# Mixer attention: both token tiles of a head group transposed in one step, DMA-transposed heads split earlier, and new issue-order marks on the scalar engine; one regrouping of precomputed weight sums

A Trainium2 kernel in Tile, reviewed for correctness before it was run.

## The reference

~~~python
import jax, jax.numpy as jnp
from jax import lax
import numpy as np
D_MODEL = 1024
BATCH = 1
SEQ = 256
DEPTH = 2
N_HEADS = 16
HEAD_DIM = 64
ATTN_DIM = N_HEADS * HEAD_DIM
ROT_DIM = HEAD_DIM // 4
ROPE_THETA = 500000.0
D_FF = 2816
FFN_RESIDUAL_WEIGHT = 0.5
N_A_LAYERS = DEPTH // 2
N_B_LAYERS = DEPTH - N_A_LAYERS
DILATION_PAIRS = ((128, 1), (512, 4), (2048, 16))
MOBA_BLOCK = 256
MOBA_TOPK = 3
MOBA_Q_CHUNK = 32
RMS_EPS = 1e-6
kernel_name = 'hybrid_dilated_moba_yoco'
def rmsnorm(x, g):
    xf = x.astype(jnp.float32)
    y = xf * lax.rsqrt(jnp.mean(xf * xf, axis=-1, keepdims=True) + RMS_EPS)
    return (y * g.astype(jnp.float32)).astype(x.dtype)
def swiglu(h, w_gate, w_up, w_down):
    return (jax.nn.silu(h @ w_gate) * (h @ w_up)) @ w_down
def partial_rotary(t, pos):
    half = ROT_DIM // 2
    inv_freq = ROPE_THETA ** (-jnp.arange(half, dtype=jnp.float32) / half)
    ang = pos.astype(jnp.float32)[:, None] * inv_freq[None, :]
    cos, sin = jnp.cos(ang), jnp.sin(ang)
    tf = t.astype(jnp.float32)
    x1, x2 = tf[..., :half], tf[..., half:ROT_DIM]
    out = jnp.concatenate([x1 * cos - x2 * sin, x1 * sin + x2 * cos, tf[..., ROT_DIM:]], axis=-1)
    return out.astype(t.dtype)
def dilated_branch(q, k, v, window, dil):
    B, H, S, Dh = q.shape
    blk = window // dil
    span = blk * dil
    s_pad = -(-S // span) * span
    L = s_pad // dil
    nb = L // blk
    def to_sub(t):
        t = jnp.pad(t, ((0, 0), (0, 0), (0, s_pad - S), (0, 0)))
        t = t.reshape(B, H, L, dil, Dh).transpose(0, 1, 3, 2, 4)
        return t.reshape(B, H, dil, nb, blk, Dh)
    qs, ks, vs = to_sub(q), to_sub(k), to_sub(v)
    def with_prev(t):
        prev = jnp.pad(t, ((0, 0), (0, 0), (0, 0), (1, 0), (0, 0), (0, 0)))[:, :, :, :-1]
        return jnp.concatenate([prev, t], axis=4)
    kk, vv = with_prev(ks), with_prev(vs)
    s = jnp.einsum('bhrnqd,bhrnkd->bhrnqk', qs, kk).astype(jnp.float32) * (HEAD_DIM ** -0.5)
    qi = jnp.arange(blk)[:, None]
    kj = jnp.arange(2 * blk)[None, :]
    diff = blk + qi - kj
    band = (diff >= 0) & (diff <= blk)
    has_prev = (jnp.arange(nb)[:, None, None] > 0) | (kj[None] >= blk)
    mask = band[None] & has_prev
    s = jnp.where(mask, s, -jnp.inf)
    m = jnp.max(s, axis=-1, keepdims=True)
    p = jnp.exp(s - m)
    l = jnp.sum(p, axis=-1, keepdims=True)
    o = jnp.einsum('bhrnqk,bhrnkd->bhrnqd', (p / l).astype(v.dtype), vv)
    lse = m + jnp.log(l)
    def from_sub(t):
        X = t.shape[-1]
        t = t.reshape(B, H, dil, L, X).transpose(0, 1, 3, 2, 4).reshape(B, H, s_pad, X)
        return t[:, :, :S]
    return from_sub(o), from_sub(lse)[..., 0]
def mixer_a(h, w_qkv, w_o, pos):
    B, S, _ = h.shape
    qkv = (h @ w_qkv).reshape(B, S, 3, N_HEADS, HEAD_DIM).transpose(2, 0, 3, 1, 4)
    q, k, v = partial_rotary(qkv[0], pos), partial_rotary(qkv[1], pos), qkv[2]
    outs, lses = [], []
    for window, dil in DILATION_PAIRS:
        o_i, lse_i = dilated_branch(q, k, v, window, dil)
        outs.append(o_i)
        lses.append(lse_i)
    wts = jax.nn.softmax(jnp.stack(lses, axis=0), axis=0)
    o = jnp.sum(wts[..., None] * jnp.stack(outs, axis=0).astype(jnp.float32), axis=0).astype(h.dtype)
    return o.transpose(0, 2, 1, 3).reshape(B, S, ATTN_DIM) @ w_o
def shared_kv(h_stream, kv_norm, kv_w, pos):
    B, S, _ = h_stream.shape
    hn = rmsnorm(h_stream, kv_norm)
    kv = (hn @ kv_w).reshape(B, S, 2, N_HEADS, HEAD_DIM).transpose(2, 0, 3, 1, 4)
    k, v = partial_rotary(kv[0], pos), kv[1]
    s_pad = -(-S // MOBA_BLOCK) * MOBA_BLOCK
    pad = ((0, 0), (0, 0), (0, s_pad - S), (0, 0))
    k_pad, v_pad = jnp.pad(k, pad), jnp.pad(v, pad)
    nb = s_pad // MOBA_BLOCK
    k_mean = jnp.mean(k_pad.reshape(B, N_HEADS, nb, MOBA_BLOCK, HEAD_DIM).astype(jnp.float32), axis=3)
    return k_pad, v_pad, k_mean.astype(k.dtype)
def mixer_b(h, w_q, w_o, k_pad, v_pad, k_mean, pos):
    B, S, _ = h.shape
    q = (h @ w_q).reshape(B, S, N_HEADS, HEAD_DIM).transpose(0, 2, 1, 3)
    q = partial_rotary(q, pos)
    nb = k_mean.shape[2]
    ksel = min(MOBA_TOPK, nb)
    k_blocks = k_pad.reshape(B, N_HEADS, nb, MOBA_BLOCK, HEAD_DIM)
    v_blocks = v_pad.reshape(B, N_HEADS, nb, MOBA_BLOCK, HEAD_DIM)
    n_chunks = S // MOBA_Q_CHUNK
    q_chunks = q.reshape(B, N_HEADS, n_chunks, MOBA_Q_CHUNK, HEAD_DIM).transpose(2, 0, 1, 3, 4)
    gather = jax.vmap(jax.vmap(lambda blocks, idx: blocks[idx]))
    scale = HEAD_DIM ** -0.5
    def chunk_attend(args):
        c, qc = args
        t = c * MOBA_Q_CHUNK + jnp.arange(MOBA_Q_CHUNK)
        own = (c * MOBA_Q_CHUNK) // MOBA_BLOCK
        gate = jnp.einsum('bhqd,bhnd->bhqn', qc, k_mean).astype(jnp.float32)
        gate = jnp.where(jnp.arange(nb) < own, gate, -jnp.inf)
        _, sel = lax.top_k(gate, ksel)
        valid = sel < own
        k_s = gather(k_blocks, sel)
        v_s = gather(v_blocks, sel)
        s_sel = jnp.einsum('bhqd,bhqnkd->bhqnk', qc, k_s).astype(jnp.float32) * scale
        s_sel = jnp.where(valid[..., None], s_sel, -jnp.inf).reshape(B, N_HEADS, MOBA_Q_CHUNK, ksel * MOBA_BLOCK)
        k_o = lax.dynamic_slice_in_dim(k_pad, own * MOBA_BLOCK, MOBA_BLOCK, axis=2)
        v_o = lax.dynamic_slice_in_dim(v_pad, own * MOBA_BLOCK, MOBA_BLOCK, axis=2)
        s_own = jnp.einsum('bhqd,bhkd->bhqk', qc, k_o).astype(jnp.float32) * scale
        causal = (own * MOBA_BLOCK + jnp.arange(MOBA_BLOCK))[None, :] <= t[:, None]
        s_own = jnp.where(causal, s_own, -jnp.inf)
        p = jax.nn.softmax(jnp.concatenate([s_sel, s_own], axis=-1), axis=-1).astype(qc.dtype)
        p_sel = p[..., :ksel * MOBA_BLOCK].reshape(B, N_HEADS, MOBA_Q_CHUNK, ksel, MOBA_BLOCK)
        p_own = p[..., ksel * MOBA_BLOCK:]
        return (jnp.einsum('bhqnk,bhqnkd->bhqd', p_sel, v_s)
                + jnp.einsum('bhqk,bhkd->bhqd', p_own, v_o))
    out = lax.map(chunk_attend, (jnp.arange(n_chunks), q_chunks))
    out = out.transpose(1, 0, 3, 2, 4).reshape(B, S, ATTN_DIM)
    return out @ w_o
def setup_inputs(seed: int = 0) -> dict:
    key = jax.random.key(seed)
    ks = jax.random.split(key, 18)
    f32 = jnp.float32
    def w(k, shape, fan_in):
        return jax.random.normal(k, shape, f32) * (fan_in ** -0.5)
    def gain(k, shape):
        return 1.0 + 0.02 * jax.random.normal(k, shape, f32)
    return {
        'x': jax.random.normal(ks[0], (BATCH, SEQ, D_MODEL), f32),
        'ffn1_norm': gain(ks[1], (DEPTH, D_MODEL)),
        'ffn1_w_gate': w(ks[2], (DEPTH, D_MODEL, D_FF), D_MODEL),
        'ffn1_w_up': w(ks[3], (DEPTH, D_MODEL, D_FF), D_MODEL),
        'ffn1_w_down': w(ks[4], (DEPTH, D_FF, D_MODEL), D_FF),
        'mix_norm': gain(ks[5], (DEPTH, D_MODEL)),
        'ffn2_norm': gain(ks[6], (DEPTH, D_MODEL)),
        'ffn2_w_gate': w(ks[7], (DEPTH, D_MODEL, D_FF), D_MODEL),
        'ffn2_w_up': w(ks[8], (DEPTH, D_MODEL, D_FF), D_MODEL),
        'ffn2_w_down': w(ks[9], (DEPTH, D_FF, D_MODEL), D_FF),
        'a_w_qkv': w(ks[10], (N_A_LAYERS, D_MODEL, 3 * ATTN_DIM), D_MODEL),
        'a_w_o': w(ks[11], (N_A_LAYERS, ATTN_DIM, D_MODEL), ATTN_DIM),
        'kv_norm': gain(ks[12], (D_MODEL,)),
        'kv_w': w(ks[13], (D_MODEL, 2 * ATTN_DIM), D_MODEL),
        'b_w_q': w(ks[14], (N_B_LAYERS, D_MODEL, ATTN_DIM), D_MODEL),
        'b_w_o': w(ks[15], (N_B_LAYERS, ATTN_DIM, D_MODEL), ATTN_DIM),
        'final_norm': gain(ks[16], (D_MODEL,)),
    }
def reference(x, ffn1_norm, ffn1_w_gate, ffn1_w_up, ffn1_w_down, mix_norm,
              ffn2_norm, ffn2_w_gate, ffn2_w_up, ffn2_w_down, a_w_qkv, a_w_o,
              kv_norm, kv_w, b_w_q, b_w_o, final_norm):
    pos = jnp.arange(x.shape[1], dtype=jnp.int32)
    h = x
    shared = None
    for layer in range(DEPTH):
        h = h + FFN_RESIDUAL_WEIGHT * swiglu(rmsnorm(h, ffn1_norm[layer]),
                                             ffn1_w_gate[layer], ffn1_w_up[layer], ffn1_w_down[layer])
        hn = rmsnorm(h, mix_norm[layer])
        if layer < N_A_LAYERS:
            h = h + mixer_a(hn, a_w_qkv[layer], a_w_o[layer], pos)
        else:
            j = layer - N_A_LAYERS
            h = h + mixer_b(hn, b_w_q[j], b_w_o[j], shared[0], shared[1], shared[2], pos)
        h = h + FFN_RESIDUAL_WEIGHT * swiglu(rmsnorm(h, ffn2_norm[layer]),
                                             ffn2_w_gate[layer], ffn2_w_up[layer], ffn2_w_down[layer])
        if layer == N_A_LAYERS - 1:
            shared = shared_kv(h, kv_norm, kv_w, pos)
    return rmsnorm(h, final_norm)
_drawn_inputs = setup_inputs
def setup_inputs(seed=0):
    import zlib
    import numpy as np
    out = dict(_drawn_inputs(seed))
    spreads = {}
    factors = {'ffn1_norm': 4.464,
     'mix_norm': 6.527,
     'ffn2_norm': 5.076,
     'kv_norm': 8.0,
     'final_norm': 2.859}
    for name, (base, spread) in spreads.items():
        noise = np.random.default_rng([zlib.crc32(name.encode()), seed]).standard_normal(out[name].shape)
        drawn = base * np.exp(spread * noise) if base else spread * noise
        out[name] = __import__('jax').numpy.asarray(drawn.astype(out[name].dtype))
    for name, factor in factors.items():
        out[name] = (out[name] * factor).astype(out[name].dtype)
    return out
~~~

## The kernel before

This version passed the check below.

Parts that the change does not touch are left out, as marked.

~~~python
from contextlib import ExitStack
import numpy as np
import concourse.bass as bass
import concourse.tile as tile
from concourse import mybir
from concourse.masks import make_identity
from concourse._compat import with_exitstack
F32 = mybir.dt.float32
F32R = mybir.dt.float32r
AF = mybir.ActivationFunctionType
ALU = mybir.AluOpType
P = 128
S = 256
NT = S // P
D = 1024
KD = D // P
F = 2816
KF = F // P
H = 16
DH = 64
HG = 4
NG = H // HG
ROT = 16
HALF = ROT // 2
Q = 32
LEAD = 4
EPS = 1e-6
SCALE = DH ** -0.5
BIG = 1e30
GAINS = [("ffn1_norm", 0), ("mix_norm", 0), ("ffn2_norm", 0), ("kv_norm", None),
         ("ffn1_norm", 1), ("mix_norm", 1), ("ffn2_norm", 1)]
LAST_O = ("o", H // 2 - 1)
GX = len(GAINS) * KD
HOMES = ("mk", "gf", "qk", "qk", "pT", "kx6", "kx4", "kx2", "kx0")
# ... lines 35 to 56 left out
def trunk(ctx: ExitStack, tc: tile.TileContext, a: dict, out: bass.AP):
    nc = tc.nc
    PS = bass.MemoryType.PSUM
    const = ctx.enter_context(tc.tile_pool(name="const", bufs=1))
    rawp = ctx.enter_context(tc.tile_pool(name="rawp", bufs=5))
    wp = ctx.enter_context(tc.tile_pool(name="wp", bufs=7))
    xp = ctx.enter_context(tc.tile_pool(name="xp", bufs=1))
    ap_ = ctx.enter_context(tc.tile_pool(name="ap", bufs=22))
    ep = ctx.enter_context(tc.tile_pool(name="ep", bufs=5))
    pp = ctx.enter_context(tc.tile_pool(name="pp", bufs=2))
    sp = ctx.enter_context(tc.tile_pool(name="sp", bufs=4))
    accp = ctx.enter_context(tc.tile_pool(name="accp", bufs=5, space=PS))
    trp = ctx.enter_context(tc.tile_pool(name="trp", bufs=3, space=PS))
    aside = ctx.enter_context(tc.tile_pool(name="aside", bufs=1, space=bass.MemoryType.DRAM))
    def atile(shape, dt=F32, name="a"):
        return ap_.tile(shape, dt, tag="a", name=name)
    def acc(name):
        return accp.tile([P, 512], F32, tag="acc", name=name)
    def flat(ap):
        return ap.rearrange("p c n -> p (c n)")
    def parts_of(hi, lo, src, scale=1.0, later=None):
        def rest():
            if isinstance(scale, float):
                return first, nc.vector.tensor_sub(lo, src, hi.bitcast(F32))
            return first, nc.vector.scalar_tensor_tensor(lo, src, scale, hi.bitcast(F32), op0=ALU.mult, op1=ALU.subtract)
        first = nc.scalar.activation(hi, src, AF.Copy, scale=scale)
        (later or (lambda call: call()))(rest)
    def etile(name, dt=F32):
        return ep.tile([P, S], dt, tag="e", name=name)
    def trt(name):
        return trp.tile([P, 512], F32, tag="tr", name=name)
    both = const.tile([P, GX + KD * S], F32, name="gains_hT")
    gT, hT = both[:, :GX], both[:, GX:].rearrange("p (k s) -> p k s", s=S)
    def load_x(engine, k, end):
        cols = slice(GX + k * S if k else 0, GX + end * S)
        engine.dma_start(both[:, cols], a["gains_xT"][:, cols])
    early = rawp.tile([P, 2, 2, 512], F32, tag="raw", name="raw_0")
    for i, n in enumerate(("gate", "up")):
        nc.scalar.dma_start(early[:, 0, i, :S], a[f"ffn1_w_{n}"][0][:P, :S])
    load_x(nc.scalar, 1, 2)
    BF16 = mybir.dt.bfloat16
    fill = nc.const_aps.tensor(1.0, [P, 512], BF16)
    busy = trt("busy")
    for i in range(9):
        nc.tensor.matmul(busy, fill[:, :P], fill, start=True, stop=True)
    mean = const.tile([P, 1], F32, name="mean")
    nc.vector.memset(mean, 1.0 / D)
    expo = const.tile([P, 1], F32, name="expo")
    nc.vector.memset(expo, -0.5)
    def table(func, after):
        scrap = sp.tile([P, 1], F32, tag="scrap", name="scrap")
        nc.scalar.activation(scrap, after, func, scale=0.0)
    table(AF.Silu, expo)
    ident = const.tile([P, P], F32, name="ident")
    make_identity(nc, ident)
    blocks_mean = const.tile([P, P], F32, name="blocks_mean")
    same = const.tile([P, Q], F32, name="same")
# ... lines 114 to 119 left out
    rot = const.tile([P, NT, 2, ROT], F32, name="rot")
    def load_mask(i):
        mask = xp.tile([P, 3 * P], F32, tag="mk", name=f"mask_{i}")
        nc.sync.dma_start(mask, a["masks"][i])
        return mask
    marks, loads = {}, []
    def queued(p):
        stack = ExitStack()
        for ins in marks.get(p, ()):
            stack.enter_context(tc.issue_after(ins.ins))
        return stack
    def unit(name, k, n, srcs, behind=()):
        raw = rawp.tile([P, k, n], F32, tag="raw", name=f"raw_{name}")
# ... lines 133 to 136 left out
        for j in range(0, k, 1024 // n):
            kk = min(1024 // n, k - j)
            wh = wp.tile([P, kk, n], F32R, tag="wh", name=f"wh_{name}_{j}")
            wl = wp.tile([P, kk, n], F32R, tag="wl", name=f"wl_{name}_{j}")
# ... lines 141 to 147 left out
    def rows(w, k0, k, c0, n):
        return w[k0 * P:(k0 + k) * P, c0:c0 + n].rearrange("(k p) n -> p k n", p=P)
    def product(accs, xh, xl, ws, first, last):
        for ac, (wh, wl) in zip(accs, ws):
            nc.tensor.matmul(ac, xh, wh, start=first, stop=False)
        for ac, (wh, wl) in zip(accs, ws):
            nc.tensor.matmul(ac, xh, wl, start=False, stop=False)
        for ac, (wh, wl) in zip(accs, ws):
            nc.tensor.matmul(ac, xl, wh, start=False, stop=last)
    def products_t(acs, wss, xs, first, last, between=None):
        for ac, ws in zip(acs, wss):
            for i, ((wh, wl), x) in enumerate(zip(ws, xs)):
# ... lines 160 to 167 left out
    def gain(k, gi, name, tag="x"):
        if tag == "x":
            if k % 2 == 0:
                twos[name] = xp.tile([P, 2, 2, S], F32R, tag=f"xx{k // 2}", name=f"x_{name}_{k}")
            x = twos[name][:, k % 2]
        else:
            x = xp.tile([P, 2, S], F32R, tag=f"{tag}{k}", name=f"x_{name}_{k}")
# ... lines 175 to 179 left out
    class Norm:
        def __init__(self, gi, name):
            self.gi, self.name, self.x, self.late, self.col, self.row = gi, name, [], [], None, None
        def block(self, k):
            self.scale(k)
            self.square(k)
        def scale(self, k):
            self.x.append(gain(k, self.gi, self.name))
        def square(self, k):
            if k % 2:
                self.two_squares(k - 1)
        def two_squares(self, k):
# ... lines 192 to 197 left out
            if k == KD - 2:
                self.ss = sp.tile([P, S], F32, tag="ss", name=f"ss_{self.name}", bufs=1)
                nc.vector.tensor_add(self.ss, self.two[:, 0], self.two[:, 1])
        def finish(self):
# ... lines 202 to 204 left out
            v = sp.tile([P, NT], F32, tag="var", name=f"v_{self.name}")
            marks[self.name] = [nc.vector.tensor_scalar_add(v, ps[:, :NT], EPS)]
            r = sp.tile([P, NT], F32, tag="rms", name=f"c_{self.name}")
            nc.gpsimd.tensor_tensor(r, v, expo.to_broadcast([P, NT]), op=ALU.pow)
            self.col = [r[:, t:t + 1] for t in range(NT)]
        def fold(self):
            turned = etile(f"t_{self.name}")
            nc.vector.transpose(turned, self.ss)
            self.part = sp.tile([P, S // Q], F32, tag="part", name=f"part_{self.name}")
            nc.vector.tensor_reduce(self.part, turned.rearrange("p (c j) -> p c j", j=Q), axis=mybir.AxisListType.X,
                                    op=ALU.add)
        def gather(self):
            ps = trt(f"row_{self.name}")[:, :S // Q]
            nc.tensor.matmul(ps, blocks_mean, self.part, start=True, stop=True)
            v = sp.tile([P, S // Q], F32, tag="vars", name=f"w_{self.name}")
            marks[self.name] = [nc.vector.tensor_scalar_add(v, ps, EPS)]
            self.root = sp.tile([P, S // Q], F32, tag="root", name=f"d_{self.name}")
            nc.gpsimd.tensor_tensor(self.root, v, expo.to_broadcast([P, S // Q]), op=ALU.pow)
        def total(self):
            def small(n):
                return sp.tile([P, S // Q], F32, tag="small", name=f"{n}_{self.name}", bufs=6)
# ... lines 226 to 234 left out
        def rooted(self):
            self.root = sp.tile([P, S // Q], F32, tag="root", name=f"d_{self.name}")
            nc.gpsimd.tensor_tensor(self.root, self.var, expo.to_broadcast([P, S // Q]), op=ALU.pow)
        def columns(self):
            r = sp.tile([P, NT], F32, tag="rms", name=f"c_{self.name}")
# ... lines 240 to 248 left out
        def halved(self):
            half = sp.tile([P, NT], F32, tag="half", name=f"h_{self.name}")
# ... lines 251 to 253 left out
        def spread(self):
            self.row = sp.tile([P, S], F32, tag="row", name=f"r_{self.name}", bufs=1)
# ... lines 256 to 259 left out
    class Agenda:
        def __init__(self):
            self.now, self.calls = 0.0, []
        def after(self, wait, call, *args):
            self.calls.append((self.now + wait, call, args))
            self.calls.sort(key=lambda c: c[0])
        def soon(self, call):
            self.after(0.7, call)
        def run_next(self):
            at, call, args = self.calls.pop(0)
            self.now = max(self.now, at)
            call(*args)
        def run(self, steps):
            for cost in steps:
                if cost is None:
                    self.run_next()
                    continue
                self.now += cost
                while self.calls and self.calls[0][0] <= self.now:
                    self.run_next()
    class Pieces:
        def __init__(self, specs, beside):
            self.specs, self.raws, self.parts, self.rest, self.behind = specs, [], [], [], None
            self.high, self.low = [], []
            self.beside = list(beside)
        def load(self, u):
            while len(self.raws) <= min(u, len(self.specs) - 1):
                name, k, n, srcs = self.specs[len(self.raws)]
                raw = rawp.tile([P, k, n], F32, tag="raw", name=f"raw_{name}")
                for dst, src in srcs:
                    loads.append(nc.sync.dma_start(raw if dst is None else raw[:, :, dst], src))
                self.raws.append(raw)
                for call in self.beside[len(self.raws) - 1:len(self.raws)]:
                    call()
        def split(self, i):
            end = 2 * len(self.specs)
            while len(self.parts) <= min(i, end - 1):
                m = len(self.parts)
                u, j = divmod(m, 2)
                self.load(u + 2)
                name, k, n, _ = self.specs[u]
                k //= 2
                raw = self.raws[u][:, j * k:j * k + k]
                wh, wl = [wp.tile([P, k, n], F32R, tag=tag, name=f"{tag}_{name}_{j}") for tag in ("wh", "wl")]
                with queued((self.behind, "high")):
                    self.high = [nc.scalar.activation(wh, raw, AF.Copy)]
                self.parts.append([(wh[:, r, :], wl[:, r, :]) for r in range(k)])
                self.rest.append(lambda wl=wl, raw=raw, wh=wh: nc.vector.tensor_sub(wl, raw, wh.bitcast(F32)))
                self.lows(m < end - 1)
        def lows(self, left):
            with queued(self.behind):
                while len(self.rest) > left:
                    self.low = [self.rest.pop(0)()]
        def __getitem__(self, i):
            return self.get(i)
        def get(self, i, lead=LEAD):
            self.split(i + lead)
            return self.parts[i]
    def joined(ac, name, s=None):
# ... lines 319 to 331 left out
    def ffn_blocks(name, wg, wu, norm, first=None, beside=(), sums=None, queue=()):
# ... lines 333 to 404 left out
        def opening():
            acs = [[(trt if 2 * i + j < 3 else acc)(f"{name}_{n}{i}") for j, n in enumerate("gu")] for i in range(4)]
            parts = []
            def split(raw, k, cols=slice(0, 512), by=2):
                wh, wl = parts[k]
                for i in range(0, 2, by):
                    nc.scalar.activation(wh[:, i:i + by, cols], raw[:, i:i + by, cols], AF.Copy)
                nc.vector.tensor_sub(wl[:, :, cols], raw[:, :, cols], wh[:, :, cols].bitcast(F32))
            def step(fs, *ks):
                sums = [(i, n) for i in fs for n in range(2)]
                wss = [[(wh[:, n, i * P:(i + 1) * P], wl[:, n, i * P:(i + 1) * P]) for wh, wl in parts[ks[0]:ks[-1] + 1]]
# ... lines 416 to 418 left out
            for k in range(KD):
                if k % 2 == 0:
                    raws = rawp.tile([P, 2, 2, 512], F32, tag="raw", name=f"raw_{k}") if k else early
                raw = raws[:, k % 2]
                parts.append([wp.tile([P, 2, 512], F32R, tag=tag, name=f"{tag}_0_{k}") for tag in ("wh", "wl")])
# ... lines 424 to 477 left out
    def left_sums(pairs, homes):
        sums, halves = {}, []
        assert len(pairs) <= len(homes)
        for i, home in zip(pairs, homes):
            if home in ("wh", "wl"):
                parts = wp.tile([P, 2, 512], F32R, tag=home, name=f"left_{i}")
                sums[i] = (parts[:, 0], parts[:, 1])
            elif home in ("mk", "gf"):
                parts = xp.tile([P, 2, 512], F32R, tag=home, name=f"left_{i}")
                sums[i] = (parts[:, 0], parts[:, 1])
            elif home == "qk":
                if not halves:
                    both = ap_.tile([P, 2, 2, 512], F32R, tag=home, name=f"left_{i}", bufs=2)
# ... lines 491 to 493 left out
            elif home == "pT":
                sums[i] = tuple(pp.tile([P, 512], F32R, tag=home, name=f"left_{i}_{j}") for j in range(2))
            else:
                sums[i] = tuple(xp.tile([P, 512], F32R, tag=f"{home[:2]}{int(home[2]) + j}", name=f"left_{i}_{j}")
# ... lines 498 to 500 left out
    class RightSums:
        def __init__(self, name, w, groups):
            self.kept, self.copies, self.moves = {}, [], []
            rows_of = w.rearrange("(i k p) (c n) -> k c p i n", k=2, p=P, n=512)
            for pairs in groups:
                m, step = len(pairs), max(pairs[-1] - pairs[0], 1)
                home = aside.tile([P, m, 4, 512], F32, tag=f"right_{name}{pairs[0]}", name=f"right_{name}{pairs[0]}")
# ... lines 508 to 520 left out
        def paced(self):
            scrap = sp.tile([P, 1], F32, tag="scrap", name="scrap")
# ... lines 523 to 525 left out
    class MadeSums:
        def __init__(self, name, w, pairs):
            home = aside.tile([P, len(pairs), 4, 512], F32, tag=f"made_{name}", name=f"made_{name}")
# ... lines 529 to 560 left out
    def together(*tables):
# ... lines 562 to 566 left out
        return [lambda f=f: run(f) for f in range(KF // 2)]
    def ffn(name, layer, which, norm, after, first=None, beside=(), homes=HOMES, fast=(), queue=(), kept={}, calls={}, late=()):
        wg, wu, wd = (a[f"ffn{which}_w_{n}"][layer] for n in ("gate", "up", "down"))
        sums = left_sums(fast, homes)
# ... lines 571 to 578 left out
    def quartered(name, w, acts, sums, kept, collected, tail=2):
# ... lines 580 to 582 left out
        begun = set()
        def add(n, ac, x, ws, last=False):
            product([ac], *x, [ws], n not in begun, last)
            begun.add(n)
        def split(n, src):
            k = src.shape[1]
            wh, wl = [wp.tile([P, k, 512], F32R, tag=tag, name=f"{tag}_{name}_{n}") for tag in ("wh", "wl")]
# ... lines 590 to 592 left out
        def load(i):
            raw = rawp.tile([P, 4, 512], F32, tag="raw", name=f"raw_{name}_{i}")
            if i in kept:
                nc.sync.dma_start(raw[:, :2], rows(w, 2 * i, 2, 0, 512))
                nc.sync.dma_start(raw[:, 2], w[(2 * i + 1) * P:(2 * i + 2) * P, 512:])
                right = rawp.tile([P, 4, 512], F32, tag="raw", name=f"raw_{name}_{i}r")
# ... lines 599 to 608 left out
            ac, bd = [xp.tile([P, 2, 512], F32, tag=f"xx{n + j}", name=f"sum_{name}_{i}{('ac', 'bd')[j]}") for j in range(2)]
# ... lines 610 to 637 left out
        for i in range(pairs):
# ... lines 639 to 650 left out
            else:
                held += [(2 * i + k, ws[2 * k:2 * k + 2]) for k in range(2)]
        def close(t, c, cols=slice(0, 512), ac=None, between=None):
            n = quarters[t][c][0] if ac is None else "end"
            whole = quarters[t][c][1] if ac is None else ac
# ... lines 656 to 662 left out
    def down(name, w, acts, sums, kept, cols, norm):
# ... lines 664 to 688 left out
        norm.late += [lambda half=half: turn(1, half) for half in range(2)]
    def down_last(name, w, acts, sums, kept, h, cols, part, after):
        def collected(shared):
            for t in range(NT):
# ... lines 693 to 695 left out
        for t in range(NT):
# ... lines 697 to 706 left out
            after(t)
    def out_t(name, pieces, base, blocks, norm, queue, tail=3):
        accs = [acc(f"ot_{name}_{i}") for i in range(KD // 2)]
        def step(i, k, ws):
            wh, wl = ws
            for j in range(2):
# ... lines 713 to 719 left out
        for k in range(KD - tail):
# ... lines 721 to 724 left out
            for i in range(KD // 2):
                if k == 0 and i == KD // 2 - 1:
                    waiting.append((i, k, ws))
                    continue
                while i == KD // 2 - 1 and waiting:
                    step(*waiting.pop(0))
                    yield 0.72
                step(i, k, ws)
# ... lines 733 to 745 left out
    def rotate(v, t, name):
        n = v.shape[1]
        both_of = sp.tile([P, n, 2, ROT], F32, tag="rot2", name=f"ra_{name}", bufs=2)
# ... lines 749 to 752 left out
    def attention(agenda, operands, mask, name, blocks, idle):
# ... lines 754 to 756 left out
        def scores(pairs):
# ... lines 758 to 769 left out
            for to, (p, i) in zip(ps, heads):
                b, own = p % (HG // 2), owns[i]
                nc.tensor.matmul(to[:, segs[0]], qk[own, 1, b, 0], qk[own, 0, 2 + b, 0], start=False, stop=True)
            for n, (to, (p, i)) in enumerate(zip(ps, heads)):
                nm = sp.tile([P, NT], F32, tag="nm", name=f"nm_{name}{p}_{i}", bufs=8)
                ls = sp.tile([P, NT], F32, tag="ls", name=f"ls_{name}{p}_{i}", bufs=8)
                sm = sms[p, i] = atile([P, 3 * P], name=f"sm_{name}{p}_{i}")
                for t, seg in reversed(list(enumerate(segs))):
                    beside = mask[:, seg]
                    if t == 0:
                        beside = sm[:, seg]
                        nc.vector.tensor_add(beside, to[:, 3 * P:], mask[:, seg])
                    most = nc.vector.tensor_tensor_reduce(sm[:, seg], to[:, seg], beside, scale=-SCALE, scalar=3e38,
                                                          op0=ALU.add, op1=ALU.min, accum_out=nm[:, t:t + 1])
                marks["max", p, i] = [most]
                agenda.after(0.7 + 0.7 * n, soften, sm, nm, ls)
        def soften(sm, nm, ls):
            for t, seg in enumerate(segs):
                nc.scalar.activation(sm[:, seg], sm[:, seg], AF.Exp, bias=nm[:, t:t + 1], scale=-1.0,
                                     accum_out=ls[:, t:t + 1])
            agenda.after(1.3, scale, sm, ls)
        def scale(sm, ls):
            nc.vector.reciprocal(ls, ls)
            for t, seg in enumerate(segs):
                done = nc.gpsimd.tensor_scalar(sm[:, seg], sm[:, seg], ls[:, t:t + 1], None, op0=ALU.mult)
            scaled.append(done)
            with tc.issue_after(done.ins):
                for call in idle.get(len(scaled), ()):
                    call()
        def turned(p, i, n):
            if n == 0:
                trs[p, i] = trt(f"pt_{name}{p}_{i}")
            nc.tensor.transpose(trs[p, i][:, n * P:(n + 1) * P], sms[p, i][:, n * P:(n + 1) * P], ident)
        def turn(p, i, begun=0):
            for n in range(begun, 3):
                turned(p, i, n)
            tr = trs[p, i][:, :3 * P]
            pT = pTs[p, i] = pp.tile([P, 2, 3 * P], F32R, tag="pT", name=f"pT_{name}{p}_{i}")
# ... lines 808 to 811 left out
        def values(p, follow=False):
# ... lines 813 to 818 left out
            for i, ac in enumerate(acs):
                pT = pTs[p, i]
                v0, v1 = [v[:, 2 * b + i] for v in vs]
                products["all", i] = ac, flat(v0), pT[:, 0, :S]
                products["new", i] = ac[:, P:], flat(v1), pT[:, 0, S:]
                products["new low", i] = ac[:DH, P:], v1[:, 0], pT[:, 1, S:]
                products["all low", i] = ac[:DH], v0[:, 0], pT[:, 1, :S]
            order = [("all", 0), ("all", 1), ("new", 0), ("new low", 0), ("all low", 0), ("new low", 1), ("all low", 1),
                     ("new", 1)]
            for n, key in enumerate(order):
                nc.tensor.matmul(*products[key], start=n == 0, stop=key == order[-1])
                if follow and key == ("all low", 0):
                    turned(p + 1, 0, 0)
            if follow:
                turn(p + 1, 0, 1)
                turn(p + 1, 1)
            for own, ac in zip(owns, acs):
                nc.scalar.activation(s[own], ac[DH:], AF.Copy)
            agenda.soon(lambda: close(p, s, acs))
        def values_on(p):
            values(p, True)
        def close(p, s, acs):
            for own, ac in zip(owns, acs):
                nc.vector.tensor_add(s[own], ac[:DH], s[own])
            x = atile([P, 2, S], F32R, name=f"oT_{name}{p}")
            def split():
                parts_of(x[:, 0], x[:, 1], s, later=lambda low: agenda.soon(lambda: marks.update({("o", p): low()})))
            agenda.soon(split)
            agenda.after(1.5, arrived, x)
        def arrived(x):
            blocks.append(x)
            if len(blocks) == KD:
                table(AF.Silu, x[:, 0, 0:1].bitcast(F32))
        return scores, turn, values, values_on
    def mixer(name, segs, plan, wo, mask, after, queue={}, beside=(), idle={}, far={}):
        n = HG * DH
        blocks, heads, qks, vss = [], {}, {}, {}
        turning, fetched = {}, {}
        specs = []
        for i, (norm, x, parts) in enumerate(segs):
            ends = [0]
            for part in parts:
                ends.append(ends[-1] + part[3])
            for k0 in range(0, KD, 4):
                specs.append((f"{''.join(part[0] for part in parts)}{name}{i}_{k0}", 4, ends[-1],
                              [(slice(at, at + c), rows(w, k0, 4, c0, c)) for at, (_, w, c0, c, _) in zip(ends, parts)]))
        base = 2 * len(specs)
        specs += [(f"{name}o_{u}", 2, D, [(None, rows(wo, 2 * u, 2, 0, D))]) for u in range(KD // 2)]
        pieces = Pieces(specs, beside)
        agenda = Agenda()
        def column(norm):
            norm.no_product()
            pieces.behind = norm.name
        slow = segs[0][0].col is None
        for norm in {id(norm): norm for norm, _, _ in segs}.values():
            for i in range(len(norm.late)):
                agenda.after(1.5 + 0.5 * i, lambda norm=norm: norm.late.pop(0)())
            if norm.col is None:
                agenda.after(9.2 if norm is segs[0][0] else 11.5, column, norm)
        scores, turn, values, values_on = attention(agenda, lambda g: (qks[g], vss.get(g)), mask, name, blocks, idle)
        def turns(p):
            for i in range(2):
                turn(p, i)
        def turn_far(kind, g, m, rt, t):
            if t == 0:
                turning[kind, g] = aside.tile([m * n // Q, Q, NT, P], F32, tag=f"far_{name}{kind}{g}",
                                              name=f"far_{name}{kind}{g}")
            to = turning[kind, g]
            part = atile([P, m * n], name=f"far_{name}{kind}{g}_{t}")
            nc.vector.transpose(part, flat(rt))
            for b in range(P // Q):
                own = slice(b * Q, (b + 1) * Q)
                nc.sync.dma_start(to[:, :, t, own].rearrange("c j i -> j c i"),
                                  part[own].rearrange("j (c i) -> j c i", i=Q))
            if t == NT - 1:
                whole = xp.tile([P, 2 * m, S], F32, tag="gf", name=f"near_{name}{kind}{g}")
                nc.sync.dma_start(whole, to.rearrange("(k c) j t i -> (c j) k (t i)", c=P // Q))
                for i in range(m):
                    fetched[kind, g + i] = whole[:, 2 * i:2 * i + 2].rearrange("p k (t i) -> p k t i", i=P)
        def turn_near(g):
            for i, kind in enumerate("qk"):
                if (kind, g) in fetched:
                    parts_of(*[qks[g][:, part, 2 * i:2 * i + 2] for part in range(2)], fetched[kind, g], later=agenda.soon)
        def turn_in(g, t):
            if t == 0:
                qks[g] = ap_.tile([P, 2, 4, NT, P], F32R, tag="qk", name=f"qk_{name}{g}", bufs=2)
            elif g == 0:
                turn_near(g)
            tr = trt(f"qt_{name}{g}_{t}")
            near = [kind for kind in "qk" if (kind, g) not in fetched]
            for i, kind in enumerate(near):
                s = heads[kind, g, t].rearrange("p a b -> p (a b)")
                for k in range(2):
                    at = (2 * i + k) * P
                    nc.tensor.transpose(tr[:, at:at + P], s[:, k * P:(k + 1) * P], ident)
            first = 2 * "qk".index(near[0])
            own = slice(first, first + 2 * len(near))
            parts_of(*[qks[g][:, i, own, t, :] for i in range(2)],
                     tr[:, :2 * len(near) * P].rearrange("p (k n) -> p k n", n=P), later=agenda.soon)
            if t == NT - 1:
                if g > 0:
                    agenda.after(0.7 * (g - 1), turn_near, g)
                for wait, step, p in plan[g]:
                    agenda.after(wait, {"s": scores, "t": turns, "v": values, "vt": values_on}[step], p)
        def behind_maxima(low):
            def call():
                with queued(("max", H // 2 - 2, 1)):
                    low()
            agenda.after(1.5, call)
        def behind_split(call, *args):
            marks["split", name] = pieces.low
            with queued(("split", name)):
                call(*args)
        def evacuate(i, t, norm, ac, parts):
            first = i == 0 and slow
            if first and t == 0:
                pieces.lows(0)
            marks["split", name] = pieces.high if first else []
            r = norm.col[t]
            soon = (lambda call: agenda.soon(lambda: behind_split(call))) if first else agenda.soon
            at, turned = 0, []
            wide = sum(c for kind, _, _, c, _ in parts if kind != "v")
            if wide:
                rt = atile([P, wide // DH, DH], name=f"rt_{name}{i}_{t}")
                with queued(("split", name)):
                    turning_on = nc.scalar.activation(flat(rt), ac[:, :wide], AF.Copy, scale=r)
                if slow and i == 1:
                    marks[pieces.behind, "high"] = [turning_on]
                soon(lambda: rotate(rt, t, f"{name}{i}_{t}"))
                kind, first = parts[0][0], parts[0][4]
                if (kind, first) in far:
                    skip, m = far[kind, first]
                    agenda.after(1.4, turn_far, kind, first + skip, m, rt[:, skip * HG:(skip + m) * HG], t)
            for kind, _, _, c, first in parts:
                for j in range(c // n):
                    src = ac[:, at:at + n]
                    if kind == "v":
                        v = atile([P, HG, 2, DH], F32R, name=f"vs_{name}{first + j}_{t}")
                        vss.setdefault(first + j, []).append(v)
                        parts_of(v[:, :, 0], v[:, :, 1], src.rearrange("p (j d) -> p j d", d=DH), r,
                                 later=behind_maxima if (i, t) == (len(segs) - 1, NT - 1) else soon)
                    else:
                        heads[kind, first + j, t] = rt[:, at // DH:at // DH + HG]
                        turned.append(first + j)
                    at += n
            for g in sorted(set(turned)):
                if ("q", g, t) in heads and ("k", g, t) in heads:
                    agenda.after(4.4 - 0.8 * t if i == 0 else 3.2, turn_in, g, t)
        def projections():
            for i, (norm, x, parts) in enumerate(segs):
                acs = [acc(f"{''.join(part[0] for part in parts)}_{name}{i}_{t}") for t in range(NT)]
                for k0 in range(0, KD, 4):
                    for t in range(NT):
                        for k in range(k0, k0 + 4):
                            w = pieces[4 * i + k // 2][k % 2]
                            product([acs[t]], *x[t](k), [w], k == 0, k == KD - 1)
                            yield 0.68
                        if k0 + 4 == KD:
                            agenda.after(10.0 if i == 0 and slow else 0.0, evacuate, i, t, norm, acs[t], parts)
        agenda.run(projections())
        agenda.run(out_t(f"{name}o", pieces, base, blocks, after, queue))
    def first(k):
        if k % 2 == 0:
            load_x(nc.sync, k, k + 2 if k else 1)
        n0.scale(k)
    n0, n1, n2 = Norm(0, "n0"), Norm(1, "n1"), Norm(2, "n2")
    n3, n5, n6 = Norm(4, "n3"), Norm(5, "n5"), Norm(6, "n6")
    f10, f20, f11, f21 = [RightSums(name, w, groups) for name, w, groups in (
        ("f10_d", a["ffn1_w_down"][0], ((1, 3),)),
        ("f20_d", a["ffn2_w_down"][0], ((2, 4), (6, 8))),
        ("f11_d", a["ffn1_w_down"][1], ((1, 3), (5, 7))),
        ("f21_d", a["ffn2_w_down"][1], ((1, 2), (4, 5), (7, 8))))]
    calls_f10 = spaced([(at, f10) for at in (2, 3, 4, 5)], [(at, f10) for at in (4, 5, 7, 8)])
    m10 = MadeSums("f10_d", a["ffn1_w_down"][0], (5, 7, 8))
    ffn("f10", 0, 1, n0, n1, first, fast=(1, 2, 3, 4, 5, 6, 7, 8), kept=m10.kept | f10.kept, calls=calls_f10,
        beside=made(m10, (2, 3, 4), (3, 4, 5)))
    nc.sync.dma_start(rot, a["rot"].rearrange("t p c n -> p t c n"))
    mask = load_mask(0)
    xs = n1.xs()
    w, n = a["a_w_qkv"][0], HG * DH
    def steps(g, first, *at):
        return [(first, "s", (2 * g, 2 * g + 1))] + [(wait, step, 2 * g + i)
                                                     for wait, step, i in zip(at, "tvtv", (0, 0, 1, 1))]
    def joined_steps(g, first, *at):
        return [(first, "s", (2 * g, 2 * g + 1))] + [(wait, step, 2 * g + i)
                                                     for wait, step, i in zip(at, ("t", "vt", "v"), (0, 0, 1))]
    def ending(at, apart=2.6):
        return [(at, "t", 4)] + [(at + apart * i + 2.1, "vt" if i < 3 else "v", 4 + i) for i in range(4)]
    kv = [(n1, xs, [("k", w, H * DH + g * n, n, g), ("v", w, 2 * H * DH + g * n, n, g)]) for g in range(2)]
    q = [(n1, xs, [("q", w, g * n, 2 * n, g)]) for g in (0, 2)]
    k2, v2 = [(n1, xs, [(kind, w, c0 + 2 * n, 2 * n, 2)]) for kind, c0 in (("k", H * DH), ("v", 2 * H * DH))]
    FAR = {("q", 0): (1, 1), ("k", 2): (0, 2)}
    mixer("a", [kv[0], q[0], kv[1], k2, q[1], v2],
          [joined_steps(0, 3.0, 11.0, 15.5, 19.8), joined_steps(1, 4.0, 12.4, 16.5, 20.7), [],
           steps(2, 2.9) + [(7.0, "s", (6, 7))] + ending(9.4, 2.7)],
          a["a_w_o"][0], mask, n2, {3: 4, 4: 5}, beside=[lambda: None] * 2 + [f20.copy] * 12, idle={4: [f20.add], 8: [f20.add] * 2, 12: [f20.add], 16: [f20.add] * 3}, far=FAR)
    calls_f20 = spaced([(at, f11) for at in range(4, 8)], [(1, f20)] + [(at, f11) for at in range(6, 10)])
    m20 = MadeSums("f20_d", a["ffn2_w_down"][0], (0, 3, 7))
    ffn("f20", 0, 2, n2, n3, fast=tuple(range(9)), queue=(6, 7) + (LAST_O,) * 6, kept=m20.kept | f20.kept,
        calls=calls_f20, beside=together(made(m20, (0, 1, 2), (1, 2, 3))))
    kx = []
    calls_f11 = spaced([(at, f11) for at in range(1, 5)], [(at, f11) for at in range(2, 10, 2)])
    m11 = MadeSums("f11_d", a["ffn1_w_down"][1], (0, 4, 8))
    ffn("f11", 1, 1, n3, n5, homes=HOMES[:5] + ("qk", "qk"), fast=tuple(range(7)), late=(7, (7, 8), ("wh", "wl")),
        beside=together([lambda k=k: kx.append(gain(k, 3, "kx", "kx")) for k in range(KD)],
                        made(m11, (0, 1, 2), (1, 2, 3))), kept=m11.kept | f11.kept, calls=calls_f11)
    mask = load_mask(1)
    xkv, xq = by_token(kx), n5.xs()
    wq, wkv = a["b_w_q"][0], a["kv_w"]
    kv = [(n3, xkv, [("k", wkv, g * n, n, g), ("v", wkv, H * DH + g * n, n, g)]) for g in range(2)]
    q = [(n5, xq, [("q", wq, g * n, 2 * n, g)]) for g in (0, 2)]
    k2, v2 = [(n3, xkv, [(kind, wkv, c0 + 2 * n, 2 * n, 2)]) for kind, c0 in (("k", 0), ("v", H * DH))]
    mixer("b", [kv[0], q[0], kv[1], k2, q[1], v2],
          [joined_steps(0, 3.0, 11.0, 15.5, 19.8), joined_steps(1, 4.0, 12.4, 16.5, 20.7), [],
           steps(2, 2.9) + [(7.0, "s", (6, 7))] + ending(9.4, 2.7)],
          a["b_w_o"][0], mask, n6, {3: 4, 4: 5}, beside=[lambda: None] * 2 + [f21.copy] * 12, idle={4: [f21.add], 8: [f21.add] * 2, 16: [f21.add] * 3}, far=FAR)
    m21 = MadeSums("f21_d", a["ffn2_w_down"][1], (0, 3))
    calls_f21 = spaced([], [(at, f21) for at in range(1, 7)])
    sums = left_sums(range(9), ("mk", "kx4", "kx6", "qk", "qk", "pT", "qk", "qk", "gf"))
    h = [[xp.tile([P, 512], F32, tag=f"kx{2 * t + c}", name=f"h_{t}_{c}") for c in range(2)] for t in range(NT)]
    turned = aside.tile([Q, KD, P // Q, 2 * P], F32, tag="turned", name="turned")
# ... lines 1040 to 1064 left out
    def finish_part(t, cols, last=False):
        n = cols.stop - cols.start
        part = sp.tile([P, 1], F32, tag="ssqf", name=f"ssq_{t}_{cols.start}", bufs=5)
# ... lines 1068 to 1079 left out
    def total(t):
        v = sp.tile([P, 1], F32, tag="varf", name=f"var_{t}")
        nc.gpsimd.tensor_scalar(v, parts[t][0], parts[t][1], EPS, op0=ALU.add, op1=ALU.add)
        return v
    def finish(t):
        v = parts[t][-1] if t else total(t)
        r = sp.tile([P, 1], F32, tag="rmsf", name=f"rms_{t}")
# ... lines 1087 to 1102 left out
    gfin = xp.tile([P, D], F32, tag="xx2", name="gfin")
# ... lines 1104 to 1107 left out
_INS = ["ffn1_w_gate", "ffn1_w_up", "ffn1_w_down", "ffn2_w_gate", "ffn2_w_up", "ffn2_w_down",
        "a_w_qkv", "a_w_o", "kv_w", "b_w_q", "b_w_o", "final_norm"]
def kernel(**inputs):
# ... lines 1111 to 1120 left out
    for name, v in [(n, inputs[n]) for n in _INS] + [("gains_xT", gains_xT), ("rot", rot), ("masks", masks)]:
        v = np.ascontiguousarray(v)
        arrays[f"in_{name}_dram"] = v
        args[name] = nc.dram_tensor(f"in_{name}_dram", v.shape, mybir.dt.from_np(v.dtype), kind="ExternalInput").ap()
    out = nc.dram_tensor("out_0_dram", (1, S, D), F32, kind="ExternalOutput").ap()
# ... lines 1126 to 1130 left out
~~~

## The change

The change transposes a head group's q and k once both token tiles are evacuated. Where one of the two kinds already arrives through the DRAM transpose, the other kind's four blocks fill a single PSUM bank and are split with one pair of instructions. The DMA-transposed heads of groups 2 and 3 are split earlier, while the q transposes are still pending. Issue-order marks keyed by piece number and by head place weight splits, evacuations and copies on the scalar queue behind chosen exponentials and splits. One set of precomputed right-hand sums for the second layer's first FFN moves from pairs (1, 3) to (1, 2).

~~~diff
--- before.py
+++ after.py
@@ -80,8 +80,9 @@
                 return first, nc.vector.tensor_sub(lo, src, hi.bitcast(F32))
             return first, nc.vector.scalar_tensor_tensor(lo, src, scale, hi.bitcast(F32), op0=ALU.mult, op1=ALU.subtract)
         first = nc.scalar.activation(hi, src, AF.Copy, scale=scale)
         (later or (lambda call: call()))(rest)
+        return first
     def etile(name, dt=F32):
         return ep.tile([P, S], dt, tag="e", name=name)
     def trt(name):
         return trp.tile([P, 512], F32, tag="tr", name=name)
@@ -277,9 +278,10 @@
                 self.now += cost
                 while self.calls and self.calls[0][0] <= self.now:
                     self.run_next()
     class Pieces:
-        def __init__(self, specs, beside):
+        def __init__(self, specs, beside, name):
+            self.name = name
             self.specs, self.raws, self.parts, self.rest, self.behind = specs, [], [], [], None
             self.high, self.low = [], []
             self.beside = list(beside)
         def load(self, u):
@@ -300,9 +302,9 @@
                 name, k, n, _ = self.specs[u]
                 k //= 2
                 raw = self.raws[u][:, j * k:j * k + k]
                 wh, wl = [wp.tile([P, k, n], F32R, tag=tag, name=f"{tag}_{name}_{j}") for tag in ("wh", "wl")]
-                with queued((self.behind, "high")):
+                with queued(("split", self.name, m)):
                     self.high = [nc.scalar.activation(wh, raw, AF.Copy)]
                 self.parts.append([(wh[:, r, :], wl[:, r, :]) for r in range(k)])
                 self.rest.append(lambda wl=wl, raw=raw, wh=wh: nc.vector.tensor_sub(wl, raw, wh.bitcast(F32)))
                 self.lows(m < end - 1)
@@ -781,13 +783,16 @@
                         nc.vector.tensor_add(beside, to[:, 3 * P:], mask[:, seg])
                     most = nc.vector.tensor_tensor_reduce(sm[:, seg], to[:, seg], beside, scale=-SCALE, scalar=3e38,
                                                           op0=ALU.add, op1=ALU.min, accum_out=nm[:, t:t + 1])
                 marks["max", p, i] = [most]
-                agenda.after(0.7 + 0.7 * n, soften, sm, nm, ls)
-        def soften(sm, nm, ls):
+                agenda.after(0.7 + 0.7 * n, soften, (p, i), sm, nm, ls)
+        def soften(head, sm, nm, ls):
             for t, seg in enumerate(segs):
-                nc.scalar.activation(sm[:, seg], sm[:, seg], AF.Exp, bias=nm[:, t:t + 1], scale=-1.0,
-                                     accum_out=ls[:, t:t + 1])
+                last = nc.scalar.activation(sm[:, seg], sm[:, seg], AF.Exp, bias=nm[:, t:t + 1], scale=-1.0,
+                                            accum_out=ls[:, t:t + 1])
+            marks["exp", name, *head] = [last]
+            if head == (5, 1):
+                marks["split", name, 29] = [last]
             agenda.after(1.3, scale, sm, ls)
         def scale(sm, ls):
             nc.vector.reciprocal(ls, ls)
             for t, seg in enumerate(segs):
@@ -831,10 +836,11 @@
                     turned(p + 1, 0, 0)
             if follow:
                 turn(p + 1, 0, 1)
                 turn(p + 1, 1)
-            for own, ac in zip(owns, acs):
-                nc.scalar.activation(s[own], ac[DH:], AF.Copy)
+            with queued(("near", name)):
+                for own, ac in zip(owns, acs):
+                    nc.scalar.activation(s[own], ac[DH:], AF.Copy)
             agenda.soon(lambda: close(p, s, acs))
         def values_on(p):
             values(p, True)
         def close(p, s, acs):
@@ -863,9 +869,9 @@
                 specs.append((f"{''.join(part[0] for part in parts)}{name}{i}_{k0}", 4, ends[-1],
                               [(slice(at, at + c), rows(w, k0, 4, c0, c)) for at, (_, w, c0, c, _) in zip(ends, parts)]))
         base = 2 * len(specs)
         specs += [(f"{name}o_{u}", 2, D, [(None, rows(wo, 2 * u, 2, 0, D))]) for u in range(KD // 2)]
-        pieces = Pieces(specs, beside)
+        pieces = Pieces(specs, beside, name)
         agenda = Agenda()
         def column(norm):
             norm.no_product()
             pieces.behind = norm.name
@@ -894,33 +900,38 @@
                 whole = xp.tile([P, 2 * m, S], F32, tag="gf", name=f"near_{name}{kind}{g}")
                 nc.sync.dma_start(whole, to.rearrange("(k c) j t i -> (c j) k (t i)", c=P // Q))
                 for i in range(m):
                     fetched[kind, g + i] = whole[:, 2 * i:2 * i + 2].rearrange("p k (t i) -> p k t i", i=P)
-        def turn_near(g):
-            for i, kind in enumerate("qk"):
+        def turn_near(g, kinds="qk"):
+            if g not in qks:
+                qks[g] = ap_.tile([P, 2, 4, NT, P], F32R, tag="qk", name=f"qk_{name}{g}", bufs=2)
+            for i, kind in enumerate(kinds):
                 if (kind, g) in fetched:
-                    parts_of(*[qks[g][:, part, 2 * i:2 * i + 2] for part in range(2)], fetched[kind, g], later=agenda.soon)
-        def turn_in(g, t):
-            if t == 0:
-                qks[g] = ap_.tile([P, 2, 4, NT, P], F32R, tag="qk", name=f"qk_{name}{g}", bufs=2)
-            elif g == 0:
+                    with queued(("exp", name, HG // 2 * g - 1, 1)):
+                        high = parts_of(*[qks[g][:, part, 2 * i:2 * i + 2] for part in range(2)], fetched[kind, g],
+                                        later=agenda.soon)
+                    marks["near", name] = [high] if g > 1 else []
+        def turn_in(g):
+            if g not in qks:
+                turn_near(g, "")
+            near = [kind for kind in "qk" if (kind, g) not in fetched]
+            first, m = 2 * "qk".index(near[0]), 2 // len(near)
+            for t0 in range(0, NT, m):
+                tr = trt(f"qt_{name}{g}_{t0}")
+                for i in range(2 * len(near)):
+                    for t in range(t0, t0 + m):
+                        s = heads[near[i // 2], g, t].rearrange("p a b -> p (a b)")
+                        at = (i * m + t - t0) * P
+                        nc.tensor.transpose(tr[:, at:at + P], s[:, i % 2 * P:(i % 2 + 1) * P], ident)
+                with queued(("near", name)):
+                    high = parts_of(*[qks[g][:, i, first:first + 2 * len(near), t0:t0 + m, :] for i in range(2)],
+                                    tr.rearrange("p (k t n) -> p k t n", t=m, n=P), later=agenda.soon)
+                if g in (0, 2):
+                    marks["split", name, 27 if g else 15] = [high]
+            if g == 1:
                 turn_near(g)
-            tr = trt(f"qt_{name}{g}_{t}")
-            near = [kind for kind in "qk" if (kind, g) not in fetched]
-            for i, kind in enumerate(near):
-                s = heads[kind, g, t].rearrange("p a b -> p (a b)")
-                for k in range(2):
-                    at = (2 * i + k) * P
-                    nc.tensor.transpose(tr[:, at:at + P], s[:, k * P:(k + 1) * P], ident)
-            first = 2 * "qk".index(near[0])
-            own = slice(first, first + 2 * len(near))
-            parts_of(*[qks[g][:, i, own, t, :] for i in range(2)],
-                     tr[:, :2 * len(near) * P].rearrange("p (k n) -> p k n", n=P), later=agenda.soon)
-            if t == NT - 1:
-                if g > 0:
-                    agenda.after(0.7 * (g - 1), turn_near, g)
-                for wait, step, p in plan[g]:
-                    agenda.after(wait, {"s": scores, "t": turns, "v": values, "vt": values_on}[step], p)
+            for wait, step, p in plan[g]:
+                agenda.after(wait, {"s": scores, "t": turns, "v": values, "vt": values_on}[step], p)
         def behind_maxima(low):
             def call():
                 with queued(("max", H // 2 - 2, 1)):
                     low()
@@ -942,9 +953,9 @@
                 rt = atile([P, wide // DH, DH], name=f"rt_{name}{i}_{t}")
                 with queued(("split", name)):
                     turning_on = nc.scalar.activation(flat(rt), ac[:, :wide], AF.Copy, scale=r)
                 if slow and i == 1:
-                    marks[pieces.behind, "high"] = [turning_on]
+                    marks["split", name, 12 + t] = [turning_on]
                 soon(lambda: rotate(rt, t, f"{name}{i}_{t}"))
                 kind, first = parts[0][0], parts[0][4]
                 if (kind, first) in far:
                     skip, m = far[kind, first]
@@ -961,10 +972,12 @@
                         heads[kind, first + j, t] = rt[:, at // DH:at // DH + HG]
                         turned.append(first + j)
                     at += n
             for g in sorted(set(turned)):
-                if ("q", g, t) in heads and ("k", g, t) in heads:
-                    agenda.after(4.4 - 0.8 * t if i == 0 else 3.2, turn_in, g, t)
+                if all((kind, g, t) in heads for kind in "qk" for t in range(NT)):
+                    if g > 1:
+                        agenda.after(0.7, turn_near, g)
+                    agenda.after(3.2, turn_in, g)
         def projections():
             for i, (norm, x, parts) in enumerate(segs):
                 acs = [acc(f"{''.join(part[0] for part in parts)}_{name}{i}_{t}") for t in range(NT)]
                 for k0 in range(0, KD, 4):
@@ -985,9 +998,9 @@
     n3, n5, n6 = Norm(4, "n3"), Norm(5, "n5"), Norm(6, "n6")
     f10, f20, f11, f21 = [RightSums(name, w, groups) for name, w, groups in (
         ("f10_d", a["ffn1_w_down"][0], ((1, 3),)),
         ("f20_d", a["ffn2_w_down"][0], ((2, 4), (6, 8))),
-        ("f11_d", a["ffn1_w_down"][1], ((1, 3), (5, 7))),
+        ("f11_d", a["ffn1_w_down"][1], ((1, 2), (5, 7))),
         ("f21_d", a["ffn2_w_down"][1], ((1, 2), (4, 5), (7, 8))))]
     calls_f10 = spaced([(at, f10) for at in (2, 3, 4, 5)], [(at, f10) for at in (4, 5, 7, 8)])
     m10 = MadeSums("f10_d", a["ffn1_w_down"][0], (5, 7, 8))
     ffn("f10", 0, 1, n0, n1, first, fast=(1, 2, 3, 4, 5, 6, 7, 8), kept=m10.kept | f10.kept, calls=calls_f10,
@@ -1008,9 +1021,9 @@
     q = [(n1, xs, [("q", w, g * n, 2 * n, g)]) for g in (0, 2)]
     k2, v2 = [(n1, xs, [(kind, w, c0 + 2 * n, 2 * n, 2)]) for kind, c0 in (("k", H * DH), ("v", 2 * H * DH))]
     FAR = {("q", 0): (1, 1), ("k", 2): (0, 2)}
     mixer("a", [kv[0], q[0], kv[1], k2, q[1], v2],
-          [joined_steps(0, 3.0, 11.0, 15.5, 19.8), joined_steps(1, 4.0, 12.4, 16.5, 20.7), [],
+          [joined_steps(0, 3.0, 10.8, 15.5, 19.8), joined_steps(1, 4.0, 12.4, 16.5, 20.7), [],
            steps(2, 2.9) + [(7.0, "s", (6, 7))] + ending(9.4, 2.7)],
           a["a_w_o"][0], mask, n2, {3: 4, 4: 5}, beside=[lambda: None] * 2 + [f20.copy] * 12, idle={4: [f20.add], 8: [f20.add] * 2, 12: [f20.add], 16: [f20.add] * 3}, far=FAR)
     calls_f20 = spaced([(at, f11) for at in range(4, 8)], [(1, f20)] + [(at, f11) for at in range(6, 10)])
     m20 = MadeSums("f20_d", a["ffn2_w_down"][0], (0, 3, 7))
@@ -1028,9 +1041,9 @@
     kv = [(n3, xkv, [("k", wkv, g * n, n, g), ("v", wkv, H * DH + g * n, n, g)]) for g in range(2)]
     q = [(n5, xq, [("q", wq, g * n, 2 * n, g)]) for g in (0, 2)]
     k2, v2 = [(n3, xkv, [(kind, wkv, c0 + 2 * n, 2 * n, 2)]) for kind, c0 in (("k", 0), ("v", H * DH))]
     mixer("b", [kv[0], q[0], kv[1], k2, q[1], v2],
-          [joined_steps(0, 3.0, 11.0, 15.5, 19.8), joined_steps(1, 4.0, 12.4, 16.5, 20.7), [],
+          [joined_steps(0, 3.0, 10.8, 15.5, 19.8), joined_steps(1, 4.0, 12.4, 16.5, 20.7), [],
            steps(2, 2.9) + [(7.0, "s", (6, 7))] + ending(9.4, 2.7)],
           a["b_w_o"][0], mask, n6, {3: 4, 4: 5}, beside=[lambda: None] * 2 + [f21.copy] * 12, idle={4: [f21.add], 8: [f21.add] * 2, 16: [f21.add] * 3}, far=FAR)
     m21 = MadeSums("f21_d", a["ffn2_w_down"][1], (0, 3))
     calls_f21 = spaced([], [(at, f21) for at in range(1, 7)])
~~~

## The check

The check is the build for the chip, then a run in the instruction-level simulator with its race detector on. The run must end, and the outputs must be finite and agree with the reference within bounds. The ways it can end:

A. it passes
B. a data race: two accesses to the same memory (SBUF, PSUM or DRAM) that nothing orders, a PSUM bank conflict among them
C. a semaphore race: a wait that different increments can meet, or an increment or clear that is not ordered with a wait and can change what the wait sees
D. deadlock or hang: instructions wait on each other for ever, whether the build finds the cycle, the simulator stops, or the run times out
E. NaN or inf turns up in an output or on the way
F. wrong values: finite, but they differ from the reference by more than the check allows
G. a read of memory that was never written or still holds another tile's data, or an access out of bounds
H. the build refuses the kernel: no space, an operand or instruction that the hardware rules do not allow, or a check of the builder such as low-precision accumulation
I. the chip stops the program with an error

## The review, before the run

**Triggering of `turn_in`.** The new test is `all((kind, g, t) in heads for kind in "qk" for t in range(NT))`. The generator's `t` does not leak out.
- Segments run k0/v0, q0/q1, k1/v1, k2/k3, q2/q3, v2/v3.
- Group 0 fires only at `evacuate(1, 1)`, group 1 at `evacuate(2, 1)`, and groups 2 and 3 at `evacuate(4, 1)`. Each fires once.

**Layout.**
- Group 0: `near` is q and k, so `m = 1`. Two banks each take four transposes at `at = i*P`. The destination `[P, 4, 1, P]` matches `tr.rearrange` with k=4.
- Groups 1 to 3: one kind is near, so `m = 2`. Offsets `(i*2 + t)*P` cover 0, 128, 256 and 384, so the whole bank is written before it is read. `first` is 2 for k and 0 for q. The DMA path fills the other half through `2 * i`, because `enumerate("qk")` keeps k at 1.
- Four transposes in one bank do not accumulate, and the old group 0 already did this.
- Three free dimensions were already used on the old `turn_near` operands.

**Trace order of writes against reads** (0.68 per step).
- Group 0: `turn_in` at step 38, low parts at step 40, `scores` at step 43.
- Group 1: 54, 56 and 60. `fetched["q", 1]` is set at about step 36.
- Groups 2 and 3: `turn_near` at 83, its lows at 85, `turn_in` at 86, its lows at 88, `scores` at 91. `fetched["k", 2]` and `fetched["k", 3]` are set near step 67.
- Every half of `qks[g]` is traced before `scores` reads it. Rotations run 0.7 after evacuation, well before the transposes.

**Slots.**
- `qk` has two. `qks[2]` and `qks[3]` are now both first written at step 83. `qks[0]` and `qks[1]` were last read by the scores at steps 43 and 60.
- `gf` has one. The k tile is loaded near step 67, after the q tile's last read at step 56.
- `tr` has three. `turn_in(0)` holds two until its lows. At step 54 `turn_in(1)` holds one, and the turn moved to 10.8 takes two more, three in all. The readers depend on no later bank.
- `a` has 22. The peak is about 17: four oT, four v, eight sm and one more. The later release of `rt` adds only a couple of tiles earlier on.
- `wh`/`wl` have seven against a lead of four, unchanged.

**New issue edges, the least trusted place.** Every mark holds an instruction already traced, so an edge alone points backward. A cycle needs a slot wait whose release lies behind the waiter.
- Pieces 12 and 13 are traced at steps 32 and 34, after the evacuations at 29 and 33.
- Piece 15 is traced at step 42, after `turn_in(0)` at 38. Piece 27 is traced at step 90, after `turn_in(2)` at 86.
- Piece 29 falls in the output projection, after exp (5, 1) at about step 96. A mark set too late would only be a no-op.
- `turn_near(3)` looks up exp (5, 1) before it exists, so no edge is added.
- Copies in `values(3)` wait for the near split of group 3. That split needs `qks[1]` free and its DMA landed, both earlier in the trace. No cycle appears.
- The marked instructions and the blocks behind them are all scalar-engine work. The edges change order only; data dependencies stay with Tile.

**Plumbing.**
- `parts_of` now returns the activation, which has `.ins` like the other marks. Low parts still go through `later`.
- `soften` gets `(p, i)`, and its key has the same four parts as the lookup.
- `Pieces` gains `name`, and the visible constructor call passes it.
- `marks["exp", name, *head]` needs Python 3.11 or newer.

**Right-hand sums.** Pairs `(1, 2)` give m=2 and step 1, a form `f21` already uses. The call counts are unchanged. Kept becomes {0, 1, 2, 4, 5, 7, 8}, disjoint from `m11`'s set before merging, and pair 2 lies in `fast`. Runs of three kept pairs already occur in `f20`.

**Numerics.** The split and matmul arithmetic is the same. Only pairs 2 and 3 swap where their sums are made.

Chances: A 88, B 1, C 1, D 4, E 0.5, F 1.5, G 1.5, H 2, I 0.5.

Forecast: A

## The result

The version passed the check. It also gave the right result on a Trainium2 chip.

## Which parts matter

Each of these was run through the same check:

- the change without its part at lines 304 to 789 (from `with queued((self.behind, "high")):`) of the kernel before: passed the check

## Why

The version passed, and it also gave the right result on a Trainium2 chip. The change without its part at lines 304 to 789 passed the same check. That part holds the piece-numbered `queued` of the weight splits and the marks set in `soften`. Neither is therefore needed for this check to pass.

**Both tiles exist before they are turned.** `turn_in` is scheduled only under `all((kind, g, t) in heads for kind in "qk" for t in range(NT))`. At 16 products of 0.68 per segment, group 0 is complete when `evacuate(1, 1)` is traced after product 33, and its `turn_in` follows at about product 38. Under the old test on one `t`, with the same wait of 3.2, `turn_in` of group 0 and its plan would be scheduled twice, the first `turn_in` at about product 34, only one product after the second tile's heads are set (not run).

**The PSUM bank is filled exactly.** For groups 1 to 3, `near` has one kind, so `m` is 2. `at = (i * m + t - t0) * P` with i and t in {0, 1} gives 0, 128, 256 and 384, and the split reads `tr.rearrange("p (k t n) -> p k t n", t=m, n=P)` in that order. Group 0 has `m` 1 and four values of i, once per token tile. Dropping the factor `m` would put two transposes on one block and leave another unwritten (not run). The Trainium skill, page "PSUM — Partial Sum Buffer", says four transposes packed into one bank are safe because nothing accumulates.

**The two halves of `qks[g]` do not collide.** `turn_near` writes `2 * i:2 * i + 2` with i from `enumerate(kinds)`, and `turn_in` starts at `2 * "qk".index(near[0])`. Passing `"k"` alone as `kinds` would give i = 0 and put k in the half of q (not run). The early `turn_near` of groups 2 and 3, near product 83, reuses slots whose last scores are traced near products 43 and 60.

**Issue edges point backward.** `queued` reads `marks.get(p, ())` while tracing, so it can only name an instruction already traced.
- Piece 12 is split just before product 33, after `evacuate(1, 0)` at 29.
- Piece 13 comes before product 35, after `evacuate(1, 1)` at 33.
- Piece 15 comes before product 43, after `turn_in(0)` at 38.
- Piece 27 comes before product 91, after `turn_in(2)` at 86.

For their data, the marked evacuations and splits need, of the weight pieces, only those of segments already multiplied. A mark set too late gives no edge, as with `turn_near(3)` and exp (5, 1).

**The copies in `values`**, from `values(3)` on, follow `("near", name)`, set by then to the split of group 3. That split needs its DRAM fetch and the slot of `qks[1]`; both come earlier in the code and neither needs those copies.

**Pairs (1, 2)** keep two members, with step 1, and stay disjoint from (0, 4, 8).

No run isolates the new transposes, the "near" edges or the regrouped pairs. They are supported by the whole passing, by the passing run without lines 304 to 789, by the chip result and by the counting above.

## On a chip

The simulator pass alone leaves open timing that differs on silicon, such as DMA latency on the DRAM route of the transposed heads. The stated Trainium2 result is a right result on the chip but does not cover every such timing. This rests on the result given and on the code; no timing is shown.

## The review in hindsight

The forecast was right. The deciding step was "Every mark holds an instruction already traced, so an edge alone points backward", followed by product counts for pieces 12, 13, 15 and 27. That reduced the deadlock question to slots: whether something a marked instruction waits for lies behind the instruction held by it. The run without lines 304 to 789 agrees with the statement that the edges change order only, as far as those edges go.

The second useful step was the offset table for `m = 2` together with the check that k stays in its own half.

One flaw is that the `tr` count covered `turn_in(0)` and product 54 but not product 86, where `turn_in(2)` and `turn_in(3)` each take a bank until their low parts near 88. By the plan, `values_on(2)` falls near product 79 and plain `values(3)` near 85, so no turn is due between 86 and 88 and two banks suffice there. The figure of about 17 for tag `a` was an estimate, not a full count.

## What to carry to other kernels

When issue-order marks are rekeyed, place each marked instruction and each instruction queued behind it in trace order, then check that nothing the marked one needs, slots included, is the queued one or comes after it. A lookup made at trace time can only yield an earlier instruction or no edge at all. When several transposes are merged into one PSUM bank, write out every offset for every trip and match it to the order in which the reader unfolds the bank. A group step that now covers several tiles needs a trigger that waits for all of them and fires once.
